# A change to a kernel

A Trainium2 kernel in Tile for eight cores. Each change is traced through the code before it is run; then its result is given, and at the end why.

## The inputs

From the reference program:

~~~python
D_MODEL = 2048
BATCH = 1
SEQ = 512
DEPTH = 1
CTX_LEN = 256
GRID_W = 64
N_MIXERS = 2
N_HEADS = 16
HEAD_DIM = D_MODEL // N_HEADS
WIN_ROWS = 8
WIN_COLS = 16
Q_COLS = 16
K_COLS = Q_COLS + WIN_COLS
POOL_WINDOWS = (2, 4, 8, 16)
N_POOL_GROUPS = len(POOL_WINDOWS)
POOL_GROUP = D_MODEL // N_POOL_GROUPS
D_FF = -(-8 * D_MODEL // (3 * 256)) * 256
N_ADA = 6
LN_EPS = 1e-5
DN_ALPHA = (2 * DEPTH) ** 0.25
DN_BETA = (8 * DEPTH) ** -0.25
N_NA_LAYERS = len([i for i in range(DEPTH) if i % N_MIXERS == 0])
N_POOL_LAYERS = DEPTH - N_NA_LAYERS
kernel_name = "hybrid_natten_pool_deepnorm_dit"
_drawn_inputs = setup_float32
def setup_float32(seed: int = 0) -> dict:
    key = jax.random.key(0)
    ks = jax.random.split(key, 20)
    f32 = jnp.float32
    def nrm(k, shape, s):
        return jax.random.normal(k, shape, f32) * s
    v_scale = jnp.concatenate([jnp.ones((2 * D_MODEL,), f32), jnp.full((D_MODEL,), DN_BETA, f32)])
    return {
        "x": nrm(ks[0], (BATCH, SEQ, D_MODEL), 1.0),
        "c": nrm(ks[1], (BATCH, D_MODEL), 1.0),
        "ctx": nrm(ks[2], (BATCH, CTX_LEN, D_MODEL), 1.0),
        "c_ctx": nrm(ks[3], (D_MODEL,), 1.0),
        "ada_w": nrm(ks[4], (DEPTH, D_MODEL, N_ADA * D_MODEL), 0.5 * D_MODEL ** -0.5),
        "ada_b": nrm(ks[5], (DEPTH, N_ADA * D_MODEL), 0.02),
        "ln_mix_g": 1.0 + nrm(ks[6], (DEPTH, D_MODEL), 0.02),
        "ln_mix_b": nrm(ks[7], (DEPTH, D_MODEL), 0.02),
        "ln_ffn_g": 1.0 + nrm(ks[8], (DEPTH, D_MODEL), 0.02),
        "ln_ffn_b": nrm(ks[9], (DEPTH, D_MODEL), 0.02),
        "na_w_qkv": nrm(ks[10], (N_NA_LAYERS, D_MODEL, 3 * D_MODEL), D_MODEL ** -0.5) * v_scale,
        "na_w_o": nrm(ks[11], (N_NA_LAYERS, D_MODEL, D_MODEL), DN_BETA * D_MODEL ** -0.5),
        "na_rpb": nrm(ks[12], (N_NA_LAYERS, N_HEADS, 2 * WIN_ROWS - 1, 2 * WIN_COLS - 1), 0.1),
        "pool_w": nrm(ks[13], (N_POOL_LAYERS, N_POOL_GROUPS, POOL_GROUP, POOL_GROUP), DN_BETA * POOL_GROUP ** -0.5),
        "pool_scale": 1.0 + nrm(ks[14], (N_POOL_LAYERS, D_MODEL), 0.05),
        "ffn_w_in": nrm(ks[15], (DEPTH, D_MODEL, 2 * D_FF), D_MODEL ** -0.5),
        "ffn_w_out": nrm(ks[16], (DEPTH, D_FF, D_MODEL), DN_BETA * D_FF ** -0.5),
    }
def setup_float32(seed=0):
    import zlib
    import numpy as np
    out = dict(_drawn_inputs(seed))
    spreads = {}
    factors = {'ctx': 7.255,
     'c_ctx': 3.069,
     'ada_b': 6.55,
     'ln_mix_g': 2.779,
     'ln_mix_b': 2.808,
     'ln_ffn_g': 23.764,
     'ln_ffn_b': 22.959,
     'na_rpb': 200.0}
    for name, (base, spread) in spreads.items():
        noise = np.random.default_rng([zlib.crc32(name.encode()), seed]).standard_normal(out[name].shape)
        drawn = base * np.exp(spread * noise) if base else spread * noise
        out[name] = __import__('jax').numpy.asarray(drawn.astype(out[name].dtype))
    for name, factor in factors.items():
        out[name] = (out[name] * factor).astype(out[name].dtype)
    return out
def setup_inputs():
    return {k: jnp.asarray(v).astype(jnp.bfloat16) for k, v in setup_float32(0).items()}
~~~

## The kernel

This version passes the check below. Parts that the changes do not touch are left out, as marked.

~~~python
from contextlib import ExitStack
import concourse.bass as bass
from concourse import mybir
AXES = ("core_a", "core_b", "hbm")
GROUPS = [list(range(8))]
BF = mybir.dt.bfloat16
F32 = mybir.dt.float32
ACTF = mybir.ActivationFunctionType
ALU = mybir.AluOpType
ENG = mybir.EngineType
AX = mybir.AxisListType
ALPHA = 2.0 ** 0.25
EPS = 1e-5
NEG = -1e30
# ... lines 15 to 24 left out
def kernel(tc, ins, outs):
    nc = tc.nc
    out = outs[0]
    with ExitStack() as st:
        pp = st.enter_context(tc.sbuf_pool(name="persist", bufs=1))
        ps = st.enter_context(tc.psum_pool(name="psum", bufs=1))
        dp = st.enter_context(tc.tile_pool(name="dram", bufs=1, space=bass.MemoryType.DRAM))
        est = ExitStack()
        ep = est.enter_context(tc.sbuf_pool(name="early", bufs=1))
        def bank(shape, dt=F32, name="bk"):
            return ps.tile(shape, dt, tag="b", bufs=6, name=name)
        def abank(shape, dt=F32, name="ab"):
            return ps.tile(shape, dt, tag="a", bufs=2, name=name)
        st.enter_context(tc.manual_schedule(engines={ENG.PE, ENG.SP, ENG.Activation, ENG.DVE}))
        pid = nc.sync.partition_id()
        def xchg(dst, src, stream, **kw):
            with tc.collective(replica_groups=GROUPS, shared_outs=[dst], sems=1, stream=stream) as cc_:
                (recv,) = cc_.sems
                inc = cc_.remote_dma_broadcast_einops(dst, src, remote_sem=recv, **kw)
                cc_.wait_inc(recv, inc, acquire=[dst])
# ... lines 45 to 50 left out
        blkq = pp.tile([128, 128], F32, name="blkq")
        nblkq = pp.tile([128, 128], F32, name="nblkq")
# ... lines 53 to 59 left out
        nc.scalar.dma_start(out=c_sb[:, 0, :], in_=ins["c"][0].rearrange("(p t) -> p t", t=16))
        nc.scalar.dma_start(out=c_sb[:, 1, :], in_=ins["c_ctx"].rearrange("(p t) -> p t", t=16))
# ... lines 62 to 64 left out
        nc.gpsimd.affine_select(out=ident[:], in_=onesf[:], pattern=[[1, 128]], compare_op=ALU.is_equal,
                                fill=0.0, base=0, channel_multiplier=-1)
        nc.gpsimd.affine_select(out=anti[:], in_=onesf[:], pattern=[[1, 128]], compare_op=ALU.is_equal,
                                fill=0.0, base=-127, channel_multiplier=1)
        nc.gpsimd.affine_select(out=rep16[:], in_=onesf[0:16, :], pattern=[[0, 8], [1, 16]], compare_op=ALU.is_equal,
                                fill=0.0, base=0, channel_multiplier=-1)
        nc.gpsimd.affine_select(out=sel8[:], in_=onesf[0:8, :], pattern=[[0, 16], [1, 8]], compare_op=ALU.is_equal,
                                fill=0.0, base=0, channel_multiplier=-1)
        nc.gpsimd.affine_select(out=identf[:], in_=onesf[:], pattern=[[1, 128]], compare_op=ALU.is_equal,
                                fill=0.0, base=0, channel_multiplier=-1)
        nc.gpsimd.memset(blkq[:], 1.0 / D)
        nc.gpsimd.affine_select(out=blkq[:], in_=blkq[:], pattern=[[-8, 16], [0, 8]], compare_op=ALU.is_ge,
                                fill=0.0, base=0, channel_multiplier=1)
        nc.gpsimd.affine_select(out=blkq[:], in_=blkq[:], pattern=[[8, 16], [0, 8]], compare_op=ALU.is_ge,
                                fill=0.0, base=7, channel_multiplier=-1)
# ... lines 80 to 82 left out
        nc.gpsimd.tensor_scalar(nblkq[:], blkq[:], -1.0, None, ALU.mult)
        nc.gpsimd.memset(mk16[:], 0.0)
        for s, j in ((0, 0), (1, 1), (2, 3)):
            m = mk16[:, s, :]
            if j == 1:
                nc.gpsimd.affine_select(out=m, in_=m, pattern=[[1, 32]], compare_op=ALU.is_ge, fill=NEG,
                                        base=-15, channel_multiplier=1)
                nc.gpsimd.affine_select(out=m, in_=m, pattern=[[-1, 32]], compare_op=ALU.is_ge, fill=NEG,
                                        base=30, channel_multiplier=-1)
            elif j == 0:
                nc.gpsimd.affine_select(out=m, in_=m, pattern=[[1, 32]], compare_op=ALU.is_ge, fill=NEG,
                                        base=-7, channel_multiplier=1)
                nc.gpsimd.affine_select(out=m[:, 16:32], in_=m[:, 16:32], pattern=[[-1, 16]], compare_op=ALU.is_ge,
                                        fill=NEG, base=22 - 16, channel_multiplier=-1)
            else:
                nc.gpsimd.affine_select(out=m[:, 0:16], in_=m[:, 0:16], pattern=[[1, 16]], compare_op=ALU.is_ge,
                                        fill=NEG, base=-23, channel_multiplier=1)
                nc.gpsimd.affine_select(out=m, in_=m, pattern=[[-1, 32]], compare_op=ALU.is_ge, fill=NEG,
                                        base=38, channel_multiplier=-1)
        nc.scalar.dma_start(out=pad[0:15, :, 16:47], in_=ins["na_rpb"][0].rearrange("h d x -> d h x"))
        adaw = ins["ada_w"][0].rearrange("(p t) (s c) -> p t s c", t=16, s=6)
        adab = ins["ada_b"].rearrange("o (s c) -> o s c", s=6)
        cols = bass.ds(pid * 256, 256)
# ... lines 106 to 112 stand in the diff
            if i == 3:
                for u in range(2):
                    for s in range(2):
                        nc.sync.dma_start(out=ada1[6 + s][:, 2 * u:2 * u + 2],
                                          in_=adaw[:, 12 + 2 * u:14 + 2 * u, s, cols])
        xs = ep.tile([128, 4, 256], BF, name="xs")
        cs = ep.tile([128, 2, 256], BF, name="cs")
        abrow = pp.tile([1, 6, 256], BF, name="abrow")
        load_ada1(0)
        nc.sync.dma_start(out=xs[:], in_=ins["x"][0].rearrange("(t p) d -> p t d", p=128)[:, :, cols])
        load_ada1(1)
        load_ada1(2)
        nc.sync.dma_start(out=abrow[:], in_=adab[:, :, cols])
        load_ada1(3)
        wq_d = ins["na_w_qkv"][0].rearrange("(k p) (s c) -> k p s c", p=128, s=3)
        wqkv = ep.tile([128, KT, 3, 256], BF, name="wqkv")
        KORD = [2 * R + i for i in range(2) for R in range(8)]
        nc.sync.dma_start(out=cs[:], in_=ins["ctx"][0].rearrange("(t p) d -> p t d", p=128)[:, :, cols])
        scr = dp.tile([2, 16, 64], BF, name="scr")
        wload = [nc.sync.dma_start(out=wqkv[:, kt], in_=wq_d[kt, :, :, cols]) for kt in KORD]
        th = pp.tile([128, 2, 16], F32, name="th")
        nc.scalar.activation(th[:], c_sb[:], ACTF.Tanh, scale=0.5)
        nc.scalar.dma_start(out=scr[:].rearrange("h d x -> d h x"), in_=pad[:])
        sc = pp.tile([128, 16, 2], BF, name="sc")
# ... lines 137 to 144 stand in the diff
        for t in range(16):
            for s in range(2):
                for i in range(2):
                    nc.tensor.matmul(pm[:, s, i], ada1[2 * (t // 4) + s][:, t % 4, i * 128:(i + 1) * 128], sc[:, t, :],
                                     start=first, stop=False, skip_group_check=True)
                    first = False
            if t == 7:
                for i in range(2):
                    for q in range(4):
                        nc.tensor.transpose(pts[i][:, q * 128:(q + 1) * 128], xs[:, q, i * 128:(i + 1) * 128],
                                            ident[:])
        for s in range(2):
            for i in range(2):
                nc.tensor.matmul(pm[:, s, i], abrow[:, s, i * 128:(i + 1) * 128], ones_row[:, 0:2],
                                 start=False, stop=True, skip_group_check=True)
        hx = [ep.tile([128, 8, 512], BF, name=f"hx{i}") for i in range(2)]
        hxc = [ep.tile([128, 8, 256], BF, name=f"hxc{i}") for i in range(2)]
        hm = [ep.tile([128, 512], BF, name=f"hm{i}") for i in range(2)]
        hc = [ep.tile([128, 256], BF, name=f"hc{i}") for i in range(2)]
        def x_send(i):
# ... lines 165 to 167 left out
            nc.scalar.copy(ho[:, 4:8], pi[:, 4:8])
            xchg(hx[i][:], hm[i][:], "j2" if i else "j0", repeat="R p f -> S p R f")
        x_send(0)
        mods = pp.tile([128, 8], F32, name="mods")
        mod = pp.tile([128, 8, 8], F32, name="mod")
        nc.scalar.copy(mods[:, 0:4], pm[:, 0].rearrange("p i v -> p (i v)"))
        mop = nc.vector.tensor_scalar(mods[:, 4:8], pm[:, 1].rearrange("p i v -> p (i v)"), 1.0, None, ALU.add)
        tc.add_manual_dep(wload[1].ins, mop.ins.name,
                          mybir.DependencyInfo(mybir.DependencyClass.Sync, mybir.DependencyReason.DATA),
                          reason="weights behind the parameter gather")
        xchg(mod[:], mods[:], "j2", repeat="R p f -> S p R f")
        for i in range(2):
            for q in range(2):
                nc.tensor.transpose(pts[i][:, 512 + q * 128:640 + q * 128], cs[:, q, i * 128:(i + 1) * 128], ident[:])
        def warm(n, rhs=None):
            pw = abank([128, 512], name="pw")
            rhs = g2r[:, 0:2].rearrange("p t f -> p (t f)") if rhs is None else rhs
            for _ in range(n):
                nc.tensor.matmul(pw[:], ident[:], rhs, start=True, stop=True)
        warm(NWARM, xs[:, 0:2].rearrange("p t f -> p (t f)"))
# ... lines 188 to 204 stand in the diff
        for i in range(8):
            nc.sync.dma_start(out=wo[:, 2 * i:2 * i + 2],
                              in_=ins["na_w_o"][0].rearrange("(k p) c -> p k c", p=128)[:, 2 * i:2 * i + 2])
        xres = pp.tile([128, 4, 256], BF, name="xres")
        nc.sync.dma_start(out=xres[:], in_=ins["x"][0][bass.ds(pid * 64, 64), :].rearrange(
            "(j a) (q f) -> (a q) j f", j=4, q=8))
        win = pp.tile([128, KT, 2 * FF], BF, name="win")
        win_d = ins["ffn_w_in"][0].rearrange("(k p) (s c) -> k p s c", p=128, s=2)
        for u in range(2):
            for kt in range(KT):
                nc.sync.dma_start(out=win[:, kt, 352 * u:352 * u + 352],
                                  in_=win_d[kt, :, 0, bass.ds(pid * FF + 352 * u, 352)])
                nc.sync.dma_start(out=win[:, kt, FF + 64 + 320 * u:FF + 384 + 320 * u],
                                  in_=win_d[kt, :, 1, bass.ds(pid * FF + 320 * u, 320)])
        nc.sync.dma_start(out=win[:, :, FF:FF + 64],
                          in_=win_d.rearrange("k p s c -> p k s c")[:, :, 1, bass.ds(pid * FF + 640, 64)])
        pmk = abank([128, 96], name="pmk")
# ... lines 222 to 253 stand in the diff
                    nc.tensor.matmul(pv[g // 2][:, g % 2], hx_k[:, g * 128:(g + 1) * 128], wqkv[:, kt, 2],
                                     start=s_ and g % 2 == 0, stop=e_, skip_group_check=True)
                if n_ == 2:
# ... lines 257 to 262 stand in the diff
            if n0 == 0:
                pkc = bank([128, 2, 256], name="pkc")
                pvc = bank([128, 2, 256], name="pvc")
            for n_ in range(n0, n0 + 8):
                kt = KORD[n_]
                s_, e_ = n_ == 0, n_ == KT - 1
                hc_k = hxc[kt % 2][:, kt // 2]
                sh_, sc_ = mods_of(kt, 1)
                nc.scalar.activation(hc_k, hc_k, ACTF.Identity, scale=sc_, bias=sh_)
                for h in range(2):
                    nc.tensor.matmul(pkc[:, h], wqkv[:, kt, 1, h * 128:(h + 1) * 128], hc_k, start=s_ and h == 0,
                                     stop=e_, skip_group_check=True)
                for g in range(2):
                    nc.tensor.matmul(pvc[:, g], hc_k[:, g * 128:(g + 1) * 128], wqkv[:, kt, 2],
                                     start=s_ and g == 0, stop=e_, skip_group_check=True)
        kT = pp.tile([128, 2, 512], BF, name="kT")
        kcT = pp.tile([128, 2, 256], BF, name="kcT")
        V = pp.tile([128, 4, 256], BF, name="V")
        Vm = pp.tile([128, 2, 256], BF, name="Vm")
        Vc = pp.tile([128, 2, 256], BF, name="Vc")
        nc.vector.tensor_copy(kT[:, 0], pk[0][:])
        nc.scalar.copy(kT[:, 1], pk[1][:])
        nc.vector.tensor_copy(kcT[:], pkc[:])
        nc.scalar.copy(V[:, 0:2], pv[0][:])
        nc.vector.tensor_copy(V[:, 2:4], pv[1][:])
        nc.scalar.copy(Vc[:], pvc[:])
        nc.gpsimd.tensor_copy(Vm[0:64, 0], V[0:64, 2])
        nc.gpsimd.tensor_copy(Vm[64:128, 0], V[64:128, 0])
        nc.gpsimd.tensor_copy(Vm[0:64, 1], V[0:64, 3])
# ... lines 292 to 310 stand in the diff
            s = bank([128, 512], name="sc_ps")
            qv = qT[:, h, j * 128:(j + 1) * 128]
            ko = kT[:, h].rearrange("p (o x) -> p o x", o=8)
            nc.tensor.matmul(s[:, 256:512], qv, kcT[:, h], start=True, stop=True)
            if j in (0, 3):
                o0 = 0 if j == 0 else 4
                nc.tensor.matmul(s[:, 0:256], qv, ko[:, o0:o0 + 4], start=True, stop=False)
            else:
                o0 = 1 if j == 1 else 3
                nc.tensor.matmul(s[:, 0:64], qv, ko[:, o0 + 3], start=True, stop=False)
                nc.tensor.matmul(s[:, 64:256], qv, ko[:, o0:o0 + 3], start=False, stop=False)
            sl = (0, 1, 1, 2)[j]
            nc.tensor.matmul(s[:, 0:256], anti[:], biast[:, h, sl].rearrange("p o x -> p (o x)"), start=False,
                             stop=True)
            ST[j, h] = s
            if post:
                att_p(j, h)
        def att_p(j, h):
# ... lines 329 to 335 stand in the diff
        def att_n(j, h):
            P, rs = ST[j, h]
            ri = pp.tile([128, 1], F32, tag="ri", bufs=4, name="ri")
            nc.vector.reciprocal(ri[:], rs[:])
            nc.vector.tensor_scalar(P[:], P[:], ri[:], None, ALU.mult)
        def att_t(j, h):
            P, rs = ST[j, h]
            pt = bank([128, 512], BF, name="ptp")
            for t in range(4):
                nc.tensor.transpose(pt[:, t * 128:(t + 1) * 128], P[:, t * 128:(t + 1) * 128], ident[:])
            PT = pp.tile([128, 512], BF, tag="PT", bufs=2, name="PT")
            nc.scalar.copy(PT[:], pt[:])
            ST[j, h] = PT
        def att_o(j, h):
            PT = ST.pop((j, h))
            hs = slice(h * 128, (h + 1) * 128)
            tl = [(V[:, 0, hs], V[:, 1, hs]), (Vm[:, 0, hs], V[:, 1, hs]), (Vm[:, 1, hs], V[:, 2, hs]),
                  (V[:, 2, hs], V[:, 3, hs])][j]
            po = bank([128, 128], name="po")
            vs = [tl[0], tl[1], Vc[:, 0, hs], Vc[:, 1, hs]]
            for t in range(4):
                nc.tensor.matmul(po[:], vs[t], PT[:, t * 128:(t + 1) * 128], start=t == 0, stop=t == 3)
# ... lines 358 to 369 stand in the diff
                                     stop=True)
        a2r = pp.tile([128, 2, 256], F32, name="a2r")
        g1r = pp.tile([128, 256], F32, name="g1r")
        g2r = pp.tile([128, 8, 256], BF, name="g2r")
        lnb = pp.tile([128, 4, 256], F32, name="lnb")
        lna = pp.tile([128, 2, 256], F32, name="lna")
        A2 = pp.tile([128, 256], F32, name="A2")
        B2 = pp.tile([128, 256], F32, name="B2")
# ... lines 378 to 386 stand in the diff
        def ln_vec():
            for i in range(2):
                pl = abank([128, 512], name="pl")
                nc.tensor.matmul(pl[:], sel8[:], lnv[:, 2 * i:2 * i + 2].rearrange("q s f -> q (s f)"), start=True,
                                 stop=True)
                nc.scalar.copy(lnb[:, 2 * i:2 * i + 2].rearrange("q s f -> q (s f)"), pl[:])
                if i == 0:
                    nc.vector.tensor_scalar(lna[:].rearrange("q s f -> q (s f)"), pl[:], ALPHA, None, ALU.mult)
        def ln_mods():
            nc.vector.tensor_tensor(A2[:], lnb[:, 0], a2r[:, 1], ALU.mult)
            nc.vector.tensor_tensor(B2[:], lnb[:, 1], a2r[:, 1], ALU.mult)
            nc.vector.tensor_tensor(B2[:], B2[:], a2r[:, 0], ALU.add)
        oTr, ysd = {}, {}
        yrec = [pp.tile([128, 2, 256], BF, name=f"yr{i}") for i in range(2)]
        def gather_o(j):
            oTr[j] = pp.tile([128, 8, 256], BF, tag="oTr", bufs=2, name="oTr")
            xchg(oTr[j][:], oTs[j][:].rearrange("p h t -> p (h t)"), f"j{j}", repeat="R p f -> S p R f")
        def wo_j(j):
            py = bank([128, 256], name="py")
            for k in range(KT):
                nc.tensor.matmul(py[:], oTr[j][:, k // 2, (k % 2) * 128:(k % 2 + 1) * 128], wo[:, k], start=k == 0,
                                 stop=k == KT - 1)
# ... lines 409 to 454 stand in the diff
            else:
# ... lines 456 to 478 stand in the diff
        def ln_out(key, nj, outs_):
            t, mv, rstd = LN[key]
            us = {}
            for n_, (dst, g, b) in enumerate(outs_):
                for jj in range(nj):
                    u = pp.tile([128, 256], F32, tag=f"lnu{n_}", bufs=2, name="lnu")
# ... lines 485 to 491 stand in the diff
            ln_in(("m", j), yrec[hf][:, jj:jj + 1], 1, xres[:, j:j + 1], ALPHA)
        def ln1_b(j):
            ln_stat(("m", j), 1)
        def ln1_c(j):
            h2b[j] = pp.tile([128, 1, 256], BF, tag="h2b", bufs=2, name="h2b")
            ln_out(("m", j), 1, [(h2b[j], A2[:], B2[:])])
        def ln1_d(j):
            hf, jj = j // 2, j % 2
            pt = abank([128, 2, 128], BF, name="pth")
            for i in range(2):
                nc.tensor.transpose(pt[:, i], h2b[j][:, 0, i * 128:(i + 1) * 128], ident[:])
            hs = pp.tile([128, 2, 8, 16], BF, tag="hs", bufs=2, name="hs")
            nc.scalar.copy(hs[:].rearrange("p i q a -> p i a q"), pt[:].rearrange("p i (a q) -> p i a q", q=8))
            xchg(h2r[hf][:, jj].rearrange("p R i q a -> p R (i q a)"), hs[:].rearrange("p i q a -> p (i q a)"),
                 f"j{j}", repeat="R p f -> S p R f")
# ... lines 507 to 522 stand in the diff
        for m in range(6):
            r0 = m * 128 if m < 5 else FF - 128
            for s in range(4):
                nc.sync.dma_start(out=wout[:, m, s * 512:(s + 1) * 512],
                                  in_=wout_d[r0:r0 + 128, s * 512:(s + 1) * 512])
        x1a = [lp.tile([128, 2, 256], F32, name=f"x1{i}") for i in range(2)]
        h2r = [lp.tile([128, 2, 8, 2, 8, 16], BF, name=f"h2r{i}") for i in range(2)]
        aT = [lp.tile([128, 6, 2, 8, 16], BF, name=f"aT{i}") for i in range(2)]
        for i in range(2):
            nc.vector.memset(aT[i][0:64, 5], 0.0)
        def ffn_in(hf, m):
            pg = bank([128, 2, 256], name="pg")
            sg = lp.tile([128, 256], F32, tag="sg", bufs=2, name="sg")
            def rhs(kt):
                return h2r[hf][:, :, :, kt % 2, kt // 2]
            if m < 5:
                for s in range(2):
                    c0 = (0, FF + 64)[s] + m * 128
                    for kt in range(KT):
                        nc.tensor.matmul(pg[:, s], win[:, kt, c0:c0 + 128], rhs(kt), start=kt == 0, stop=kt == KT - 1)
                nc.scalar.activation(sg[:], pg[:, 0], ACTF.Silu)
                nc.vector.tensor_tensor(aT[hf][:, m].rearrange("p j R a -> p (j R a)"), sg[:], pg[:, 1], ALU.mult)
            else:
                for kt in range(KT):
                    nc.tensor.matmul(pg[:, 0], win[:, kt, 640:768], rhs(kt), start=kt == 0, stop=kt == KT - 1)
# ... lines 548 to 554 stand in the diff
            cut = [(0, 512), (512, 512), (1024, 512)] + ([(1536, 256), (1792, 256)] if j == 3 else [(1536, 512)])
            for c0, w in cut:
                po = bank([128, w], name="po2")
                for m in range(6):
                    nc.tensor.matmul(po[:], aT[hf][:, m, jj].rearrange("p R a -> p (R a)"), wout[:, m, c0:c0 + w],
                                     start=m == 0, stop=m == 5)
                nc.vector.tensor_tensor(y2[:].rearrange("p q f -> p (q f)")[:, c0:c0 + w], po[:],
                                        g2r[:].rearrange("p q f -> p (q f)")[:, c0:c0 + w], ALU.mult)
            rc = lp.tile([128, 8, 256], BF, tag="rc", bufs=2, name="rc")
            xchg(rc[:], y2[:], f"j{j}", rearrange="R (S a) q f -> S (a q) R f")
            y2r[j] = rc
        oview = out[0].rearrange("(R j a) (q f) -> j (a q) R f", R=8, j=4, q=8)
        def fin_a(j, on_pe):
            hf, jj = j // 2, j % 2
            if on_pe:
                pr = bank([128, 1, 256], name="pr")
                nc.tensor.matmul(pr[:, 0], identf[:], x1a[hf][:, jj], start=True, stop=False)
                for R in range(8):
                    nc.tensor.matmul(pr[:, 0], ident[:], y2r[j][:, R], start=False, stop=R == 7)
                ln_in(("f", j), pr, 1, None, 1.0)
            else:
                pr = lp.tile([128, 1, 256], F32, tag="prs", bufs=1, name="prs")
                nc.vector.tensor_reduce(pr[:, 0], y2r[j][:].rearrange("p R f -> p f R"), AX.X, ALU.add)
                ln_in(("f", j), pr, 1, x1a[hf][:, jj:jj + 1], 1.0)
# ... lines 579 to 610 stand in the diff
        gather_o(3)
        ln1_e(0)
        ln1_e(1)
        ffn_in(0, 2)
        wo_j(2)
        wo_j(3)
        ln1_a(2)
        ffn_in(0, 3)
        ln1_b(2)
        ln1_c(2)
        ln1_a(3)
        ffn_in(0, 4)
        ln1_d(2)
        ln1_b(3)
        ln1_c(3)
        ffn_in(0, 5)
        ln1_d(3)
        ln1_e(2)
        ln1_e(3)
        ffn_out(0)
        ffn_out(1)
        ffn_in(1, 0)
        ffn_in(1, 1)
        fin_a(0, False)
        ffn_in(1, 2)
        fin_b(0)
        fin_a(1, False)
        ffn_in(1, 3)
        ffn_in(1, 4)
        fin_b(1)
        ffn_in(1, 5)
        ffn_out(2)
        ffn_out(3)
        fin_a(2, True)
# ... lines 645 to 647 stand in the diff
~~~

## The check

Each version is built for the chip and then run in the instruction-level simulator with its race detector on. The run must end, and the outputs must be finite and agree with the reference within bounds. A version can fail by a data race, a semaphore race, a deadlock, NaN or inf, wrong values, a read of memory that it has not written, or a refusal by the build. The simulator fills memory that was never written with NaN and refuses most reads of bytes that still belong to an earlier tile. Tile gives a tile its slot at its first write; tiles of one tag take their slots in the order in which the code first writes them, while other ready work may be reordered; a deadlock over slots is found when the kernel is built.

## Change 1, to the kernel above

~~~diff
--- before.py
+++ after.py
@@ -106,7 +106,7 @@
         ada1 = []
         def load_ada1(i):
             for s in range(2):
-                t = ep.tile([128, 4, 256], BF, tag="ada", bufs=14, name="ada1")
+                t = ep.tile([128, 4, 256], BF, tag="ada", bufs=12, name="ada1")
                 if i < 3:
                     nc.sync.dma_start(out=t[:], in_=adaw[:, 4 * i:4 * i + 4, s, cols])
                 ada1.append(t)
@@ -137,8 +137,12 @@
         s1 = pp.tile([128, 2, 16], F32, name="s1")
         nc.vector.scalar_tensor_tensor(s1[:], th[:], 1.0, c_sb[:], ALU.add, ALU.mult)
         nc.vector.tensor_scalar(sc[:].rearrange("p t v -> p v t"), s1[:], 0.5, None, ALU.mult)
-        scr_b = ep.tile([128, 16, 128], BF, name="scr_b")
-        nc.vector.tensor_copy(scr_b[:], sc[:, :, 0:1].to_broadcast([128, 16, 128]))
+        scf = pp.tile([128, 16], F32, name="scf")
+        nc.vector.tensor_scalar(scf[:], s1[:, 0], 0.5, None, ALU.mult)
+        onesb = pp.tile([128, 128], BF, name="onesb")
+        nc.gpsimd.memset(onesb[:], 1.0)
+        scr_b = ep.tile([128, 6, 128], BF, name="scr_b")
+        nc.vector.tensor_copy(scr_b[:], sc[:, 10:16, 0:1].to_broadcast([128, 6, 128]))
         pm = abank([128, 2, 2, 2], name="pm")
         pts = [bank([128, 768], BF, name=f"pt{i}") for i in range(2)]
         first = True
@@ -188,17 +192,9 @@
         def c_send(i):
             (nc.scalar.copy if i else nc.vector.tensor_copy)(hc[i][:], pts[i][:, 512:768])
             xchg(hxc[i][:], hc[i][:], "j3" if i else "j1", repeat="R p f -> S p R f")
-        bt = pp.tile([128, 2, 512], BF, name="bt")
-        sap = scr[:]
-        for r in range(8):
-            src = bass.AP(sap.tensor, sap.offset + r * 64, [[1, 16], [1024, 2], [1, 512]])
-            nc.sync.dma_start(out=bt[16 * r:16 * r + 16], in_=src)
-        lnv = pp.tile([8, 4, 256], BF, name="lnv")
-        for i, n in enumerate(("ln_mix_g", "ln_mix_b", "ln_ffn_g", "ln_ffn_b")):
-            nc.sync.dma_start(out=lnv[:, i], in_=ins[n][0].rearrange("(q f) -> q f", q=8))
         ada2 = []
         for t in range(16):
-            a = ep.tile([128, 4, 256], BF, tag="ada", bufs=14, name="ada2")
+            a = ep.tile([128, 4, 256], BF, tag="ada", bufs=12, name="ada2")
             nc.sync.dma_start(out=a[:], in_=adaw[:, t, 2:6, cols])
             ada2.append(a)
         wo = pp.tile([128, KT, 256], BF, name="wo")
@@ -222,32 +218,59 @@
         nc.tensor.matmul(pmk[:], rep16[:], mk16[:].rearrange("c s k -> c (s k)"), start=True, stop=True)
         mk = pp.tile([128, 3, 32], BF, name="mk")
         nc.vector.tensor_copy(mk[:].rearrange("p s k -> p (s k)"), pmk[:])
-        biast = pp.tile([128, 2, 3, 4, 64], BF, name="biast")
-        OFF = (0, -8, -16)
-        for h in range(2):
-            btv = bt[:, h].rearrange("p (r x) -> p r x", x=64)
-            for s in range(3):
-                for (slot, ok, n) in (((0, 0, 4),) if s != 1 else ((0, 3, 1), (1, 0, 3))):
-                    x0 = 16 + OFF[s] + 8 * ok
-                    for u in range(n):
-                        nc.gpsimd.tensor_tensor(
-                            out=biast[:, h, s, slot + u].rearrange("p (r c) -> p r c", c=8),
-                            in0=btv[:, :, x0 + 8 * u:x0 + 8 * u + 8],
-                            in1=mk[:, s, 8 * (ok + u):8 * (ok + u) + 8].unsqueeze(1).to_broadcast([128, 8, 8]),
-                            op=ALU.add)
         pk = [bank([128, 512], name=f"pk{h}") for h in range(2)]
         pv = [bank([128, 2, 256], name=f"pv{g}") for g in range(2)]
         pkc = pvc = None
         def mods_of(kt, v):
             R, a = kt // 2, 2 * (kt % 2) + v
             return mod[:, R, a:a + 1], mod[:, R, 4 + a:5 + a]
+        bt = pp.tile([128, 2, 512], BF, name="bt")
+        lnv = pp.tile([8, 4, 256], BF, name="lnv")
+        biast = pp.tile([128, 2, 3, 4, 64], BF, name="biast")
+        def bias_tiles():
+            sap = scr[:]
+            for r in range(8):
+                src = bass.AP(sap.tensor, sap.offset + r * 64, [[1, 16], [1024, 2], [1, 512]])
+                nc.scalar.dma_start(out=bt[16 * r:16 * r + 16], in_=src)
+            for i, n in enumerate(("ln_mix_g", "ln_mix_b", "ln_ffn_g", "ln_ffn_b")):
+                nc.scalar.dma_start(out=lnv[:, i], in_=ins[n][0].rearrange("(q f) -> q f", q=8))
+            OFF = (0, -8, -16)
+            for h in range(2):
+                btv = bt[:, h].rearrange("p (r x) -> p r x", x=64)
+                for s in range(3):
+                    for (slot, ok, n) in (((0, 0, 4),) if s != 1 else ((0, 3, 1), (1, 0, 3))):
+                        x0 = 16 + OFF[s] + 8 * ok
+                        for u in range(n):
+                            nc.gpsimd.tensor_tensor(
+                                out=biast[:, h, s, slot + u].rearrange("p (r c) -> p r c", c=8),
+                                in0=btv[:, :, x0 + 8 * u:x0 + 8 * u + 8],
+                                in1=mk[:, s, 8 * (ok + u):8 * (ok + u) + 8].unsqueeze(1).to_broadcast([128, 8, 8]),
+                                op=ALU.add)
+        NDV = 10
+        acc = ep.tile([128, 1024], F32, name="acc")
+        accb = ep.tile([128, 1024], BF, name="accb")
+        def ada2_dve(t):
+            w = ada2[t][:].rearrange("p s c -> p (s c)")
+            if t == 0:
+                nc.vector.tensor_scalar(acc[:], w, scf[:, t:t + 1], None, ALU.mult)
+            else:
+                dst = accb if t == NDV - 1 else acc
+                nc.vector.scalar_tensor_tensor(dst[:], w, scf[:, t:t + 1], acc[:], ALU.mult, ALU.add)
         for n0 in (0, 8):
+            if n0:
+                for n_ in range(8, 16):
+                    hx_k = hx[1][:, n_ - 8]
+                    sh_, sc_ = mods_of(KORD[n_], 0)
+                    nc.vector.tensor_scalar(hx_k, hx_k, sc_, sh_, ALU.mult, ALU.add)
+                for t in range(NDV):
+                    ada2_dve(t)
             for n_ in range(n0, n0 + 8):
                 kt = KORD[n_]
                 s_, e_ = n_ == 0, n_ == KT - 1
                 hx_k = hx[kt % 2][:, kt // 2]
                 sh_, sc_ = mods_of(kt, 0)
-                nc.vector.tensor_scalar(hx_k, hx_k, sc_, sh_, ALU.mult, ALU.add)
+                if n0 == 0:
+                    nc.vector.tensor_scalar(hx_k, hx_k, sc_, sh_, ALU.mult, ALU.add)
                 for h in range(2):
                     nc.tensor.matmul(pk[h][:], wqkv[:, kt, 1, h * 128:(h + 1) * 128], hx_k, start=s_, stop=e_)
                 for g in range(4):
@@ -257,6 +280,7 @@
                     c_send(0)
                 elif n_ == 3:
                     x_send(1)
+                    bias_tiles()
                 elif n_ == 5:
                     c_send(1)
                     del pts[:]
@@ -292,19 +316,27 @@
         nc.gpsimd.tensor_copy(Vm[64:128, 1], V[64:128, 1])
         qT = pp.tile([128, 2, 512], BF, name="qT")
         SCL = 128.0 ** -0.5
-        def q_head(hf, h):
-            pq = bank([128, 256], name="pq") if hf else abank([128, 256], name="pq")
-            for n_, kt in enumerate(KORD):
+        pqs = {}
+        def q_unit(hf, h, u):
+            if u == 0:
+                pqs[hf, h] = abank([128, 256], name="pq")
+            pq = pqs[hf, h]
+            for n_ in range(4 * u, 4 * u + 4):
+                kt = KORD[n_]
                 nc.tensor.matmul(pq[:], wqkv[:, kt, 0, h * 128:(h + 1) * 128],
                                  hx[kt % 2][:, kt // 2, hf * 256:(hf + 1) * 256], start=n_ == 0, stop=n_ == KT - 1)
-            for jj in range(2):
-                j = 2 * hf + jj
-                qo = qT[:, h, j * 128:(j + 1) * 128].rearrange("p (r o c) -> p o r c", r=8, o=2)
-                qi = pq[:, jj * 128:(jj + 1) * 128].rearrange("p (o r c) -> p o r c", r=8, o=2)
-                if jj == 0:
-                    nc.scalar.mul(qo, qi, SCL)
-                else:
-                    nc.vector.tensor_scalar(qo, qi, SCL, None, ALU.mult)
+            if u == 3:
+                for jj in range(2):
+                    j = 2 * hf + jj
+                    qo = qT[:, h, j * 128:(j + 1) * 128].rearrange("p (r o c) -> p o r c", r=8, o=2)
+                    qi = pq[:, jj * 128:(jj + 1) * 128].rearrange("p (o r c) -> p o r c", r=8, o=2)
+                    if jj == 0:
+                        nc.scalar.mul(qo, qi, SCL)
+                    else:
+                        nc.vector.tensor_scalar(qo, qi, SCL, None, ALU.mult)
+        def q_head(hf, h):
+            for u in range(4):
+                q_unit(hf, h, u)
         oTs = [pp.tile([128, 2, 128], BF, name=f"oTs{j}") for j in range(4)]
         ST = {}
         def att_s(j, h, post=True):
@@ -329,7 +361,7 @@
             s = ST[j, h]
             nm = pp.tile([128, 1], F32, tag="nm", bufs=4, name="nm")
             nc.vector.tensor_reduce(nm[:], s[:], AX.X, ALU.max, negate=True)
-            P = pp.tile([128, 512], BF, tag="P", bufs=3, name="P")
+            P = pp.tile([128, 512], BF, tag="P", bufs=4, name="P")
             rs = pp.tile([128, 1], F32, tag="rs", bufs=4, name="rs")
             nc.scalar.activation(P[:], s[:], ACTF.Exp, bias=nm[:], accum_out=rs[:])
             ST[j, h] = (P, rs)
@@ -358,12 +390,14 @@
             nc.vector.tensor_copy(oTs[j][:, h], po[:])
         psm = [None, None]
         def ada2_unit(t):
-            if t == 0:
+            if t == NDV:
                 psm[:] = [abank([128, 512], name=f"a2{i}") for i in range(2)]
             for i in range(2):
-                nc.tensor.matmul(psm[i][:], scr_b[:, t], ada2[t][:, 2 * i:2 * i + 2].rearrange("p s c -> p (s c)"),
-                                 start=t == 0, stop=False)
+                nc.tensor.matmul(psm[i][:], scr_b[:, t - NDV], ada2[t][:, 2 * i:2 * i + 2].rearrange("p s c -> p (s c)"),
+                                 start=t == NDV, stop=False)
             if t == 15:
+                for i in range(2):
+                    nc.tensor.matmul(psm[i][:], onesb[:], accb[:, 512 * i:512 * i + 512], start=False, stop=False)
                 for i in range(2):
                     nc.tensor.matmul(psm[i][:], ones_row[:],
                                      abrow[:, 2 + 2 * i:4 + 2 * i].rearrange("p s c -> p (s c)"), start=False,
@@ -378,9 +412,9 @@
         def ada2_send():
             a2s = pp.tile([16, 2, 256], F32, name="a2s")
             g2s = pp.tile([128, 256], BF, name="g2s")
+            nc.scalar.copy(g1r[:], psm[0][:, 0:256])
             nc.vector.tensor_copy(a2s[:, 0], psm[0][0:16, 256:512])
             nc.vector.tensor_scalar(a2s[:, 1], psm[1][0:16, 0:256], 1.0, None, ALU.add)
-            nc.scalar.copy(g1r[:], psm[0][:, 0:256])
             nc.scalar.copy(g2s[:], psm[1][:, 256:512])
             xchg(a2r[:], a2s[:], "j2", repeat="R a s f -> S (a R) s f")
             xchg(g2r[:], g2s[:], "j3", repeat="R p f -> S p R f")
@@ -409,46 +443,51 @@
             ysd[j] = pp.tile([128, 256], BF, tag="ysd", bufs=2, name="ysd")
             nc.vector.tensor_tensor(ysd[j][:], py[:], g1r[:], ALU.mult)
             xchg(yrec[j // 2][:, j % 2], ysd[j][:], f"j{j}", rearrange="R (S a) f -> S (a R) f")
-        q_head(0, 0)
-        q_head(0, 1)
         A = [(0, 0), (0, 1), (1, 0), (1, 1)]
         B = [(2, 0), (2, 1), (3, 0), (3, 1)]
-        U = iter(range(16))
-        def fill(n):
-            for _ in range(n):
-                t = next(U, None)
-                if t is not None:
-                    ada2_unit(t)
+        q_head(0, 0)
+        ln_vec()
+        q_head(0, 1)
         att_s(*A[0])
-        fill(1)
+        ada2_unit(10)
+        ada2_unit(11)
         att_s(*A[1])
         att_n(*A[0])
-        fill(3)
+        ada2_unit(12)
+        ada2_unit(13)
         att_t(*A[0])
         att_s(*A[2])
         att_n(*A[1])
-        fill(2)
+        ada2_unit(14)
+        ada2_unit(15)
+        ada2_send()
         att_t(*A[1])
         att_o(*A[0])
         att_s(*A[3])
         att_n(*A[2])
-        fill(2)
+        q_unit(1, 0, 0)
+        q_unit(1, 0, 1)
         att_t(*A[2])
         att_o(*A[1])
         gather_o(0)
         att_n(*A[3])
-        fill(2)
+        q_unit(1, 0, 2)
+        q_unit(1, 0, 3)
         att_t(*A[3])
         att_o(*A[2])
-        fill(2)
+        q_unit(1, 1, 0)
         att_o(*A[3])
         gather_o(1)
-        fill(16)
-        ada2_send()
+        q_unit(1, 1, 1)
+        q_unit(1, 1, 2)
         wo_j(0)
+        ln_mods()
+        q_unit(1, 1, 3)
+        est.close()
         LN = {}
         def ln_in(key, y_ap, nj, res, alpha):
-            stt = pp.tile([128, 2, nj], F32, tag=f"lns{nj}", bufs=2, name="lns")
+            st0 = pp.tile([128, 1], F32, tag="lns0", bufs=2, name="lns0")
+            st1 = pp.tile([128, 1], F32, tag="lns1", bufs=2, name="lns1")
             sq = pp.tile([128, nj, 256], BF, tag=f"lnq{nj}", bufs=1, name="lnq")
             if res is None:
                 t = y_ap
@@ -456,23 +495,23 @@
                 t = pp.tile([128, nj, 256], F32, tag=f"lnt{nj}", bufs=2, name="lnt")
             for jj in range(nj):
                 if res is None:
-                    nc.vector.tensor_reduce(stt[:, 0, jj:jj + 1], t[:, jj], AX.X, ALU.add)
+                    nc.vector.tensor_reduce(st0[:], t[:, jj], AX.X, ALU.add)
                 else:
                     nc.vector.scalar_tensor_tensor(t[:, jj], res[:, jj], alpha, y_ap[:, jj], ALU.mult, ALU.add,
-                                                   accum_out=stt[:, 0, jj:jj + 1])
-                nc.scalar.activation(sq[:, jj], t[:, jj], ACTF.Square, accum_out=stt[:, 1, jj:jj + 1])
-            LN[key] = (t, stt)
+                                                   accum_out=st0[:])
+                nc.scalar.activation(sq[:, jj], t[:, jj], ACTF.Square, accum_out=st1[:])
+            LN[key] = (t, st0, st1)
         def ln_stat(key, nj):
-            t, stt = LN[key]
+            t, st0, st1 = LN[key]
             pst = abank([128, 3], name="pst")
             nc.tensor.matmul(pst[:, 2:3], epsr[:], onef[:], start=True, stop=False, skip_group_check=True)
-            nc.tensor.matmul(pst[:, 0:1], nblkq[:], stt[:, 0], start=False, stop=True, skip_group_check=True)
-            nc.tensor.matmul(pst[:, 1:3], blkq[:], stt[:].rearrange("p s j -> p (s j)"), start=False, stop=True,
-                             skip_group_check=True)
-            mv = pp.tile([128, 3], F32, tag="lnm", bufs=2, name="lnm")
-            nc.vector.tensor_copy(mv[:], pst[:])
+            nc.tensor.matmul(pst[:, 0:1], nblkq[:], st0[:], start=False, stop=True, skip_group_check=True)
+            nc.tensor.matmul(pst[:, 1:2], blkq[:], st0[:], start=False, stop=True, skip_group_check=True)
+            mv = pp.tile([128, 2], F32, tag="lnm", bufs=2, name="lnm")
+            nc.vector.tensor_copy(mv[:], pst[:, 0:2])
+            nc.tensor.matmul(pst[:, 2:3], blkq[:], st1[:], start=False, stop=True, skip_group_check=True)
             ve = pp.tile([128, 1], F32, tag="lnve", bufs=2, name="lnve")
-            nc.vector.scalar_tensor_tensor(ve[:], mv[:, 0:1], mv[:, 1:2], mv[:, 2:3], ALU.mult, ALU.add)
+            nc.vector.scalar_tensor_tensor(ve[:], mv[:, 0:1], mv[:, 1:2], pst[:, 2:3], ALU.mult, ALU.add)
             rstd = pp.tile([128, 1], F32, tag="lnr", bufs=2, name="lnr")
             nc.gpsimd.tensor_tensor(out=rstd[:], in0=ve[:], in1=neghalf[:, 0:1], op=ALU.pow)
             LN[key] = (t, mv, rstd)
@@ -485,7 +524,9 @@
                     nc.vector.scalar_tensor_tensor(u[:], t[:, jj], mv[:, 0:1], g, ALU.add, ALU.mult)
                     us[jj] = u
                 for jj in range(nj):
-                    nc.vector.scalar_tensor_tensor(dst[:, jj], us[jj][:], rstd[:, jj:jj + 1], b, ALU.mult, ALU.add)
+                    op = nc.vector.scalar_tensor_tensor(dst[:, jj], us[jj][:], rstd[:, jj:jj + 1], b, ALU.mult,
+                                                        ALU.add)
+            return op
         h2b = {}
         def ln1_a(j):
             hf, jj = j // 2, j % 2
@@ -507,16 +548,11 @@
         def ln1_e(j):
             hf, jj = j // 2, j % 2
             ln_out(("m", j), 1, [(x1a[hf][:, jj:jj + 1], lna[:, 0], lna[:, 1])])
-        ln_vec()
-        ln_mods()
-        q_head(1, 0)
         ln1_a(0)
         wo_j(1)
         ln1_b(0)
         ln1_c(0)
         ln1_a(1)
-        q_head(1, 1)
-        est.close()
         lp = st.enter_context(tc.sbuf_pool(name="late", bufs=1, reuse_waits="tile"))
         wout = lp.tile([128, 6, D], BF, name="wout")
         wout_d = ins["ffn_w_out"][0]
@@ -548,7 +584,7 @@
                 nc.scalar.activation(sg[64:128], pg[0:64, 0], ACTF.Silu)
                 nc.vector.tensor_tensor(aT[hf][64:128, m].rearrange("p j R a -> p (j R a)"), sg[64:128],
                                         pg[64:128, 0], ALU.mult)
-        y2r = {}
+        y2r, fins = {}, {}
         def ffn_out(j):
             hf, jj = j // 2, j % 2
             y2 = lp.tile([128, 8, 256], BF, tag="y2", bufs=2, name="y2")
@@ -579,32 +615,34 @@
         def fin_b(j):
             ln_stat(("f", j), 1)
             ob = lp.tile([128, 1, 256], BF, tag="ob", bufs=2, name="ob")
-            ln_out(("f", j), 1, [(ob, lnb[:, 2], lnb[:, 3])])
+            obop = ln_out(("f", j), 1, [(ob, lnb[:, 2], lnb[:, 3])])
             fin = lp.tile([128, 8, 256], BF, tag="fin", bufs=2, name="fin")
             xchg(fin[:], ob[:, 0], f"j{j}", repeat="R p f -> S p R f")
-            nc.sync.dma_start(out=oview[j], in_=fin[:])
+            fins[j] = (obop, nc.sync.dma_start(out=oview[j], in_=fin[:]))
+        att_s(*B[0], post=False)
         ln1_d(0)
+        att_s(*B[1], post=False)
         ln1_b(1)
-        att_s(*B[0], post=False)
+        att_p(*B[0])
         ln1_c(1)
-        att_p(*B[0])
-        att_s(*B[1])
+        att_s(*B[2], post=False)
         ln1_d(1)
-        warm(5)
+        att_p(*B[1])
         att_n(*B[0])
-        att_s(*B[2])
+        att_s(*B[3], post=False)
+        att_p(*B[2])
         att_n(*B[1])
+        att_t(*B[0])
+        att_p(*B[3])
+        att_n(*B[2])
         ffn_in(0, 0)
-        att_t(*B[0])
         att_t(*B[1])
         att_o(*B[0])
-        att_s(*B[3])
-        att_n(*B[2])
-        ffn_in(0, 1)
+        att_n(*B[3])
         att_t(*B[2])
         att_o(*B[1])
         gather_o(2)
-        att_n(*B[3])
+        ffn_in(0, 1)
         att_t(*B[3])
         att_o(*B[2])
         att_o(*B[3])
@@ -645,3 +683,6 @@
         fin_b(2)
         fin_a(3, True)
         fin_b(3)
+        tc.add_manual_dep(fins[2][1].ins, fins[3][0].ins.name,
+                          mybir.DependencyInfo(mybir.DependencyClass.Sync, mybir.DependencyReason.DATA),
+                          reason="store behind the last gather")
~~~

### Trace

1. The hunks, in order.
- Tag "ada": 14 to 12 slots, SBUF, for ada1 and ada2.
- New scf [128,16] F32, onesb [128,128] BF; scr_b shrinks to six columns of sc.
- The bt and lnv loads leave SP.
- bias_tiles now loads bt and lnv on ACT and does the Pool adds, called at `n_ == 3`; new acc and accb; ada2_dve; the second half's hx scaling is hoisted.
- q_head is split into q_unit, always on tag "a".
- P goes from 3 to 4 slots.
- ada2_unit covers t = 10..15 plus a matmul on accb.
- ada2_send: the g1r copy moves to the front.
- The main order is rewritten; ln_vec, ln_mods, est.close are earlier.
- stt becomes st0 and st1; pst column 2 is finished after a DVE read of columns 0:2.
- ln_out returns its op; phase B is reordered, warm(5) goes; a manual dependency is added at the end.

2. Can the "ada" ring stall SP for ever? ada1 takes tiles 0..7, ada2[t] is tile 8+t. ada2[0..3] take new slots. ada2[4] waits for ada1[0], ada2[11] for ada1[7], all freed by the pm matmuls on PE. ada2[12] waits for ada2[0], now read only by ada2_dve(0); ada2[15] waits for ada2_dve(3). Those DVE ops need hx[1] received, hence x_send(1), which is issued at `n_ == 3`. Nothing printed in that path needs an SP instruction behind ada2[12], provided xchg does not use SP. The old code bears on that: its ada2[14] waited for ada2_unit(0), which sits behind the same exchanges, and it ran. ada2_dve(9) needs ada2[9], whose load precedes ada2[12] on SP. There is no cycle.

3. Is the DVE sum the same quantity? ada2[t] holds `adaw[:, t, 2:6, cols]`, 1024 wide. scf is 0.5·s1[:,0], the value that sc carries in BF16. t = 0 writes acc; t = 5 does acc = w·scf + acc; t = 9 writes accb. `onesb` as lhsT sums accb over partitions into every row. PE adds t = 10..15 with `scr_b[:, t - NDV]`, indices 0..5, from columns 10..15 of sc. The halves 512·i match `2 * i:2 * i + 2`. `start=t == NDV` falls on the first matmul of each bank, and the bias row ends the group. One BF16 rounding per element remains, which is small.

4. Operands: scf is an F32 `[P, 1]` scalar, and the other inputs start at partition 0 in SBUF. accb is written once, not accumulated in BF16; h2b is likewise a BF output of scalar_tensor_tensor. onesb is set by a Pool memset before its read.

5. Hoisted scaling: KORD[8..15] are kt = 1, 3, .., 15, so `hx[1][:, n_ - 8]` equals `hx[kt % 2][:, kt // 2]`. The loop scales only under `if n0 == 0`, so nothing is scaled twice.

6. Does bias_tiles read scr before it has landed? The write is an ACT DMA and the reads are now ACT DMAs too. The Trainium skill's DMA page says that the same queue does not order such a pair; a completion wait is needed. scr is a pool tile and the AP is built on `sap.tensor`, so the dependency is tracked and a semaphore wait emitted; no order by queue is relied on. mk is written before, and biast is first read in att_s, later in the code. The last read of scr ends at 15+448+1024+511 = 1998, below 2048.

7. Tag "a", two slots, in first-write order: pm, pw, pmk, pq00, pl, pl, pq01, psm0, psm1, pq10, pq11, pst and so on. Each needs the tile two back freed by code already issued. pl(1) needs pq00: read at u == 3, earlier. pq01 needs pl(0): copies in ln_vec. psm1 needs pq01. pq10 needs psm0, and `ada2_send()` stands before `q_unit(1, 0, 0)`; pq11 needs psm1, likewise. pst of ln1_b(0) needs pq10, read at its u == 3. All close.

8. Tag "b", six slots. After pkc and pvc: sA0, sA1, ptA0, sA2, ptA1, poA0, sA3, ptA2, poA1, ptA3, poA2, poA3, py0, py1, sB0..sB3, ptB0, pg, ptB1, poB0. sA3 needs sA0, read by its att_p. sB0 needs poA1; sB3 needs poA3; ptB0 needs py0; pg needs py1; ptB1 needs sB0, and `att_p(*B[0])` is earlier. PT, two slots: att_t(B2) needs PT of B0, and att_o(B0) precedes it; att_t(B3) follows att_o(B1). P with four slots holds all of B. Every att_n follows its att_p, and every att_t its att_n. gather_o(2) follows both heads of oTs[2].

9. pst: the eps matmul with start clears the bank's bits and sets column 2; columns 0 and 1 then find clear bits and overwrite, each written once. Then DVE copies `pst[:, 0:2]` and PE adds st1 into column 2, whose bit is set, giving eps + E[t²]. Could DVE's read and PE's write meet in the bank? That would be the PSUM page's collision, but the accesses are to one tile, and same-bank accesses of two engines within a tensor are serialized. The read between matmuls is allowed by that page. ve takes one PSUM input, pst, which is legal; mv now has two columns and ln_out's printed lines use column 0 only.

10. st0 and st1 have two slots each: a(0), b(0), a(1), then b(1) before a(2). The accumulators of DVE and ACT now go to separate tiles. Clear.

11. est.close comes after `q_unit(1, 1, 3)`, the last reader of wqkv and hx; ada2, accb and scr_b end at ada2_send. ln1_a works in pp and needs nothing from lp. ln_mods follows ada2_send, which fills a2r, and ln_vec, which fills lnb. g1r is copied before wo_j(0) reads it. Per stream, the exchanges still alternate in one order on all cores.

12. The manual dependency has the form of the wload/mop one: an earlier SP DMA tied to a later DVE op, "behind". So the store of fin 2 waits for obop of 3. That op needs y2r[3] and pst. fin(3) reuses the slot of fin(1), whose store precedes store 2 on SP. No cycle; the opposite direction closes too.

13. Space: ep changes by −4096 −2560 +6144 = −512 bytes; pp by +64 +256 +1024 and about 64 for lns, so +1408. Net growth is about 0.9 KiB while ep is open. Printed tiles put the total near the limit, but constants are left out and the usable size is only given as approximate, so a total cannot be formed. This stays open.

14. No fault is established. The riskiest new access is PE's late add into pst column 2 beside DVE's read of the same bank, closed by the same-tile bank ordering around `nc.vector.tensor_copy(mv[:], pst[:, 0:2])`. Next is the shorter "ada" ring, closed by ada2_dve(0..3) needing nothing behind it on SP. A refusal for space is the remaining doubt. The forecast is a pass.

Verdict before the run: it passes the check (chance of passing: 77 in 100).

### Result

The version passed the check.

## Why change 1 passed

A near version deadlocked:

~~~text
concourse.bass_interp.DeadlockException: Deadlock detected!
Tile pth_1118 (needed by I-1119, InstMatmult from kernel.py::542) is waiting for a slot of tag 'a' of pool 'psum' (bufs=2); all of that tag's slots are held by pst_1022, pst_1096.
If the tiles on a line above must be live at the same time, raise bufs= for their tag or give some of them another tag.
~~~

From that version to this one:

~~~diff
--- before.py
+++ after.py
@@ -508,8 +508,9 @@
             nc.tensor.matmul(pst[:, 0:1], nblkq[:], st0[:], start=False, stop=True, skip_group_check=True)
             nc.tensor.matmul(pst[:, 1:2], blkq[:], st0[:], start=False, stop=True, skip_group_check=True)
+            mv = pp.tile([128, 2], F32, tag="lnm", bufs=2, name="lnm")
+            nc.vector.tensor_copy(mv[:], pst[:, 0:2])
             nc.tensor.matmul(pst[:, 2:3], blkq[:], st1[:], start=False, stop=True, skip_group_check=True)
-            mv = pst
             ve = pp.tile([128, 1], F32, tag="lnve", bufs=2, name="lnve")
-            nc.vector.scalar_tensor_tensor(ve[:], mv[:, 0:1], mv[:, 1:2], mv[:, 2:3], ALU.mult, ALU.add)
+            nc.vector.scalar_tensor_tensor(ve[:], mv[:, 0:1], mv[:, 1:2], pst[:, 2:3], ALU.mult, ALU.add)
             rstd = pp.tile([128, 1], F32, tag="lnr", bufs=2, name="lnr")
             nc.gpsimd.tensor_tensor(out=rstd[:], in0=ve[:], in1=neghalf[:, 0:1], op=ALU.pow)
~~~

It holds because `ln_stat` copies the statistics out of PSUM: `mv = pp.tile([128, 2], F32, tag="lnm", bufs=2, name="lnm")` and `nc.vector.tensor_copy(mv[:], pst[:, 0:2])`. After `ve` reads `pst[:, 2:3]`, nothing reads `pst`, so its slot of tag "a" (two slots) is free.

The near version had `mv = pst`, and LN[key] carries `mv` on to `ln_out`. `ln1_c` reads it, and `ln1_e` reads it once more. `ln1_e(0)` and `ln1_e(1)` stand only after `gather_o(3)`.

The calls run `ln1_b(0)`, `ln1_d(0)`, `ln1_b(1)`, `ln1_d(1)`. The `pth` of `ln1_d(0)` is freed by its copy to `hs`, and the second `pst` takes that slot. `ln1_d(1)` then finds both slots occupied: the message names `pst_1022` and `pst_1096` as holders and `pth_1118` as the tile that waits, by this order those of `ln1_b(0)`, `ln1_b(1)` and `ln1_d(1)`. The slots open only at `ln1_e`, behind PE work that follows this `pth`.

The message gives the rule: a tile waits while every slot of its tag is held. Copying all three columns, `nc.vector.tensor_copy(mv[:], pst[:])`, protected the older kernel. The build found the deadlock, before any run in the simulator.

On a chip. No chip run of this version is shown, and a pass in the simulator leaves that open.

The trace in hindsight. The forecast was right, but the risk that the near version met was not traced. Step 7 stops at "pst and so on" and "All close", before `pst` and `pth` alternate. Its "Each needs the tile two back freed" is false: any free slot serves, for `pst_1096` got one while `pst_1022`, two back, was still held. Step 8 applies the same false rule to tag "b" when it says that a tile needs the one six back, as in "sA3 needs sA0"; its counts are right, but any free slot of the six would serve.

Step 9 noted that `ln_out` uses column 0, but not that this use lasts until `ln1_e`. Step 11's "ada2, accb and scr_b end at ada2_send" is false: their last reads are in `ada2_unit(15)`, just before it.

The slot numbers of steps 2 and 8, 1998 in step 6 and −512 and +1408 in step 13 recount. Step 2 guessed at xchg and SP; step 13 left space open. The pass settles both for the check.

To carry over. When a tile of a two-slot PSUM tag is kept under another name for later code, find its last reader, including second calls such as `ln1_e`, and count the tiles of that tag first written before it. A copy to SBUF ends the hold only if every later reader uses the copy.
